# A change to a kernel

A Trainium2 kernel in Tile. Each change is traced through the code before it is run; then its result is given, and at the end why.

## The inputs

From the reference program:

~~~python
D_MODEL = 1024
BATCH = 1
SEQ = 1024
DEPTH = 1
HEAD_DIM = 64
DIFF_HEADS = 4
DIFF_WIDTH = DIFF_HEADS * 2 * HEAD_DIM
NSA_HEADS = 8
NSA_KV_HEADS = 2
NSA_GROUP = NSA_HEADS // NSA_KV_HEADS
NSA_WIDTH = NSA_HEADS * HEAD_DIM
NSA_KV_WIDTH = NSA_KV_HEADS * HEAD_DIM
CMP_BLOCK = 32
CMP_STRIDE = 16
CMP_HIDDEN = 128
SEL_BLOCK = 64
SEL_TOPN = 16
WINDOW = 512
N_GATES = 3 * NSA_HEADS
Q_BLOCK = 128
SEL_Q_BLOCK = 32
MIX_WIDTH = DIFF_WIDTH + NSA_WIDTH
D_FF = -(-8 * D_MODEL // (3 * 256)) * 256
N_ALIBI = DIFF_HEADS + NSA_HEADS
LN_EPS = 1e-5
RMS_EPS = 1e-5
NEG_INF = -1e30
DEEPNORM_ALPHA = (2.0 * DEPTH) ** 0.25
DEEPNORM_BETA = (8.0 * DEPTH) ** -0.25
OFF_DQ = 0
OFF_DK = OFF_DQ + DIFF_WIDTH
OFF_DV = OFF_DK + DIFF_WIDTH
OFF_NQ = OFF_DV + DIFF_WIDTH
OFF_CK = OFF_NQ + NSA_WIDTH
OFF_CV = OFF_CK + NSA_KV_WIDTH
OFF_SK = OFF_CV + NSA_KV_WIDTH
OFF_SV = OFF_SK + NSA_KV_WIDTH
OFF_WK = OFF_SV + NSA_KV_WIDTH
OFF_WV = OFF_WK + NSA_KV_WIDTH
N_IN = OFF_G + N_GATES
~~~

The reference program's inputs, by name, type and shape:

~~~text
x: float32 [1, 1024, 1024]
w_in: float32 [1, 1024, 2840]
diff_lq1: float32 [1, 64]
diff_lk1: float32 [1, 64]
diff_lq2: float32 [1, 64]
diff_lk2: float32 [1, 64]
diff_subln_g: float32 [1, 128]
cmp_pe_k: float32 [1, 32, 64]
cmp_w1_k: float32 [1, 2048, 128]
cmp_w2_k: float32 [1, 128, 64]
cmp_pe_v: float32 [1, 32, 64]
cmp_w1_v: float32 [1, 2048, 128]
cmp_w2_v: float32 [1, 128, 64]
w_out: float32 [1, 1024, 1024]
ln1_g: float32 [1, 1024]
ln1_b: float32 [1, 1024]
w_gate: float32 [1, 1024, 2816]
w_up: float32 [1, 1024, 2816]
w_down: float32 [1, 2816, 1024]
ln2_g: float32 [1, 1024]
ln2_b: float32 [1, 1024]
~~~

## The kernel

This version passes the check below. Parts that the changes do not touch are left out, as marked.

~~~python
import math
from contextlib import ExitStack
import numpy as np
import concourse.bass as bass
import concourse.tile as tile
from concourse import mybir
from concourse.masks import make_identity
from concourse._compat import with_exitstack
F32 = mybir.dt.float32
F32R = mybir.dt.float32r
AF = mybir.ActivationFunctionType
ALU = mybir.AluOpType
AX = mybir.AxisListType
P = 128
T = 1024
DM = 1024
NB = T // P
KT = DM // P
DFF = 2816
NF = DFF // P
NCMP = 63
WIN_BLOCKS = 5
AHEAD = 1.25
BACK_LATER = 60
FILL_LATER = 2000
BIG = 1.0e30
ALPHA = float(np.float32(2.0 ** 0.25))
LAM_INIT = 0.8 - 0.6 * math.exp(-0.3 * 0)
SLOPES = [float(v) for v in (2.0 ** (-8.0 * (np.arange(12) + 1) / 12)).astype(np.float32)]
EPS = 1e-5
@with_exitstack
def layer_kernel(ctx: ExitStack, tc: tile.TileContext, xT, x, w_t, w_vg, w_dv, lam_in, subln,
                 pe, w1, w2, w_out, ln1, w_gate, w_up, w_down, ln2, out):
    nc = tc.nc
    const = ctx.enter_context(tc.tile_pool(name="const", bufs=1))
    big = ctx.enter_context(tc.tile_pool(name="big", bufs=8))
    slots = ctx.enter_context(tc.tile_pool(name="slots", bufs=1))
    psum = ctx.enter_context(tc.tile_pool(name="psum", bufs=1, space=bass.MemoryType.PSUM))
    dram = ctx.enter_context(tc.tile_pool(name="dram", bufs=1, space=bass.MemoryType.DRAM))
    def ps_s():
        return psum.tile([P, 512], F32, tag="S", name="psS", bufs=2)
    def ps_t():
        return psum.tile([P, 512], F32, tag="T", name="psT", bufs=3)
    def ps_o():
        return psum.tile([P, 512], F32, tag="O", name="psO", bufs=1)
    def ps_m():
        return psum.tile([P, 512], F32, tag="M", name="psM", bufs=2)
    def slot(n, dt=F32R):
        return slots.tile([P, 1024], dt, tag=f"slot{n}", name=f"slot{n}", bufs=1)
    def w_tile(dt=F32R):
        return slots.tile([P, 1024], dt, tag="w", name="w", bufs=5)
    mix_d = dram.tile([NB, P, KT, P], F32, name="mix_d")
    wo_d = dram.tile([2, 4, P, 1024], F32, name="wo_d")
    x1_d = dram.tile([NB, P, DM], F32, name="x1_d")
    a_d = dram.tile([NF // 2, 7, P, 512], F32, name="a_d")
    t_d = dram.tile([NF // 2, 7, P, 512], F32, name="t_d")
    def split(src, hi, lo, l_eng="dve"):
        nc.scalar.copy(hi, src)
        eng = nc.vector if l_eng == "dve" else nc.gpsimd
        eng.tensor_sub(lo, src, hi.bitcast(F32))
    def load_split(src, hi, lo, n=1024, l_eng="dve", land=None, pieces=1):
        raw = land or w_tile(F32)
        for k in range(pieces):
            cs = slice(k * n // pieces, (k + 1) * n // pieces)
            nc.sync.dma_start(raw[:, cs], src[:, cs])
            split(raw[:, cs], hi[:, cs], lo[:, cs], l_eng)
        return hi, lo
    def load_split_here(src, hi, lo, l_eng="dve", order=(0,)):
        n = 1024 // len(order)
        for k in order:
            raw = lo[:, k * n:(k + 1) * n].bitcast(F32)
            nc.sync.dma_start(raw, src[:, k * n:(k + 1) * n])
            split(raw, hi[:, k * n:(k + 1) * n], lo[:, k * n:(k + 1) * n], l_eng)
        return hi, lo
    def w_tiles():
        lo = w_tile()
        return w_tile(), lo
    def big_tile(dt=F32R):
        return big.tile([P, 2, 1024], dt, tag="big", name="big")
    def big_tiles():
        t = big_tile()
        return [t[:, 0, :], t[:, 1, :]]
    def mm3(acc, ah, al, bh, bl, first, last, more=False):
        nc.tensor.matmul(acc, lhsT=ah, rhs=bh, start=first, stop=False, skip_group_check=more)
        nc.tensor.matmul(acc, lhsT=ah, rhs=bl, start=False, stop=False, skip_group_check=more)
        nc.tensor.matmul(acc, lhsT=al, rhs=bh, start=False, stop=last, skip_group_check=more)
    ident = const.tile([P, P], F32, name="ident")
    make_identity(nc, ident)
    mhalf = const.tile([P, 8], F32, name="mhalf")
    nc.gpsimd.memset(mhalf, -0.5)
    def rsqrt(dst, src, mul):
        n = src.shape[-1]
        nc.gpsimd.tensor_scalar(dst, src, mul, EPS, op0=ALU.mult, op1=ALU.add)
        nc.gpsimd.tensor_tensor(dst, dst, mhalf[:, :n], op=ALU.pow)
    xs = {}
    def load_x(hf, kp, pieces=1):
        xs[hf, kp] = load_split(xT[hf, kp], *big_tiles(), land=slot((0, 1, 6, 7)[kp], F32), pieces=pieces)
    def x_at(k, t0, n):
        hf, c = divmod(t0, 512)
        c += (k % 2) * 512
        return [v[:, c:c + n] for v in xs[hf, k // 2]]
    with ExitStack() as ctx_a:
        pa = ctx_a.enter_context(tc.tile_pool(name="pa", bufs=1))
        def small(shape, tag, bufs, dt=F32):
            return pa.tile(shape, dt, tag=tag, name=tag, bufs=bufs)
        def proj_rows(parts, n, i, ps):
            for wh, wl, k0, nk in parts:
                for kk in range(nk):
                    k = k0 + kk
                    mm3(ps[:, :n], *x_at(k, i * P, P), wh[:, kk * n:(kk + 1) * n], wl[:, kk * n:(kk + 1) * n],
                        k == 0, k == KT - 1)
                    yield 0.33
        def move(dst, src):
            nc.sync.dma_start(dst.bitcast(F32), src.bitcast(F32))
        def evac_k(out):
            def f(hf, ps):
                cs = slice(hf * 512, (hf + 1) * 512)
                for g in range(2):
                    own = slice(g * 64, g * 64 + 64)
                    other = slice(64 - g * 64, 128 - g * 64)
                    nc.scalar.copy(out[g][own, cs], ps[own])
                    nc.vector.tensor_sub(out[g][other, cs], ps[own], out[g][own, cs].bitcast(F32))
            return f
        def evac_q(q, scale, ps):
            nc.scalar.activation(q[0][:, 0:512], ps, AF.Copy, scale=scale)
            nc.vector.scalar_tensor_tensor(q[0][:, 512:1024], ps, scale, q[0][:, 0:512].bitcast(F32),
                                           op0=ALU.mult, op1=ALU.subtract)
            move(q[1][0:64, :], q[0][64:128, :])
            move(q[1][64:128, :], q[0][64:128, :])
            move(q[0][64:128, :], q[0][0:64, :])
        w2s = const.tile([P, 2, 64], F32, name="w2s")
        pes = const.tile([P, 2, 16], F32, name="pes")
        kcc = [const.tile([P, 64], F32R, name=f"kcc{g}") for g in range(2)]
        vcc = [const.tile([P, P], F32R, name=f"vcc{g}") for g in range(2)]
# ... lines 135 to 180 left out
        def evac_c(A):
            def f(hf, ps):
                for g in range(2):
                    src = ps[g * 64:g * 64 + 64]
                    c0 = hf * 512
                    nc.scalar.copy(A[g][0:64, c0:c0 + 512], src)
                    if hf == 0:
                        nc.vector.tensor_copy(A[g][64:128, 0:511], src[:, 1:512])
                    else:
                        nc.vector.tensor_copy(A[g][64:128, 511:1023], src)
            return f
        dsel = pa.tile([P, 1024], F32, tag="dsel", name="dsel", bufs=1)
        dwin = pa.tile([P, 640], F32, tag="dwin", name="dwin", bufs=1)
        qscale = pa.tile([P, 12], F32, tag="qscale", name="qscale", bufs=1)
        valid = pa.tile([P, 8], F32, tag="valid", name="valid", bufs=1)
        lam = pa.tile([P, 4], F32, tag="lam", name="lam", bufs=1)
        g08 = pa.tile([P, 1], F32, tag="g08", name="g08", bufs=1)
        gates = pa.tile([P, 8, 24], F32, tag="gates", name="gates", bufs=1)
        def masks():
# ... lines 200 to 223 left out
            nc.vector.tensor_sub(lam[:, 0:1], lam[:, 3:4], lam[:, 2:3])
            nc.vector.tensor_scalar(lam[:, 0:1], lam[:, 0:1], -LAM_INIT, None, op0=ALU.add)
            nc.sync.dma_start(g08, subln)
            nc.vector.tensor_scalar(g08, g08, 1.0 - LAM_INIT, None, op0=ALU.mult)
        def q_of(qt, i, a):
            q = qt[1 + i // 4][a]
            c = (i % 4) * P
            return q[:, c:c + P], q[:, 512 + c:512 + c + P]
        def scores(q, k, k0, width, dist, slope, m, t):
            n = (width + 511) // 512
            w = width // n
            for h in range(n):
                ps = ps_s()
                ks = slice(k0 + h * w, k0 + (h + 1) * w)
                nc.tensor.matmul(ps[:, :w], lhsT=q[0], rhs=k[:, ks], start=True, stop=False)
                nc.tensor.matmul(ps[:, :w], lhsT=q[1], rhs=k[:, ks], start=False, stop=True)
                if h == 0 and n == 2:
                    m0 = pa.tile([P, 1], F32, tag="m0", name="m0", bufs=4)
                nc.vector.tensor_tensor_reduce(out=t[:, h * w:(h + 1) * w], in0=ps[:, :w],
                                               in1=dist[:, h * w:(h + 1) * w], scale=slope,
                                               scalar=3.0e38 if h == 0 else m0, op0=ALU.add, op1=ALU.min,
                                               accum_out=m if h == n - 1 else m0)
        def t_tiles(width):
            if width <= 512:
                t = pa.tile([P, 1024], F32, tag="t", name="t", bufs=6)
                return [t[:, 0:512], t[:, 512:1024]]
            return [pa.tile([P, 1024], F32, tag="t", name="t", bufs=6) for _ in range(2)]
        def exps(t, width, m, r):
            nc.scalar.activation(t[:, :width], t[:, :width], AF.Exp, bias=m, scale=-1.0, accum_out=r)
        def pt_tile():
            return pa.tile([P, 1024], F32R, tag="pt", name="pt", bufs=3)
        def transposed(srcs, rows=P):
            tp = ps_t()
            for n, s in enumerate(srcs):
                nc.tensor.transpose(tp[:rows, n * P:(n + 1) * P], s, ident)
            w = len(srcs) * P
            pt = pt_tile().rearrange("p (h n) -> p h n", h=2)
            if rows == P:
                split(tp[:, :w], pt[:, 0, :w], pt[:, 1, :w])
            else:
                nc.scalar.copy(pt[0:rows, 0, :w], tp[0:rows, :w])
                nc.vector.tensor_sub(pt[rows:2 * rows, 0, :w], tp[0:rows, :w], pt[0:rows, 0, :w].bitcast(F32))
            return pt
        def nsa_units(p, qt, K, V):
            g = p // 2
# ... lines 269 to 271 left out
            def cmp_front(hf):
                pc = pa.tile([P, 2, 4, 64], F32, tag="pc", name="pc", bufs=2)
                ps = ps_s()
                for a in range(2):
                    for i4 in range(4):
                        q = q_of(qt, hf * 4 + i4, a)
                        o = ps[:, (a * 4 + i4) * 64:(a * 4 + i4 + 1) * 64]
                        nc.tensor.matmul(o, lhsT=q[0], rhs=kcc[g], start=True, stop=False)
                        nc.tensor.matmul(o, lhsT=q[1], rhs=kcc[g], start=False, stop=True)
                st = small([P, 3, 2, 4], "cst", 2)
                nc.scalar.copy(pc.rearrange("p a i n -> p (a i n)"), ps)
                nc.gpsimd.affine_select(pc, pc, pattern=[[0, 2], [P, 4], [-16, 64]], base=hf * 512 - 31,
                                        channel_multiplier=1, compare_op=ALU.is_ge, fill=BIG)
# ... lines 285 to 340 left out
        def diff_units(h, qt, kd, V):
            slope = SLOPES[h]
            state = {}
            def make(i):
                hf, i4 = divmod(i, 4)
                width = (i + 1) * P
                ts = []
                def front():
                    m = small([P, 2], "m", 4)
                    if i4 == 0:
                        state["r0", hf] = small([P, 4], "r0", 2)
                    r0, r1 = state["r0", hf][:, i4:i4 + 1], small([P, 1], "r1", 4)
                    ts.extend(t_tiles(width))
                    for c in range(2):
                        scores(q_of(qt, i, c), kd[c], 0, width, dsel[:, 1024 - width:], slope, m[:, c:c + 1], ts[c])
                        exps(ts[c], width, m[:, c:c + 1], r1 if c else r0)
                    nc.vector.reciprocal(r1, r1)
                    nc.vector.scalar_tensor_tensor(r1, r0, lam[:, 0:1], r1, op0=ALU.mult, op1=ALU.mult)
                    cut = width * 5 // 8
                    nc.vector.scalar_tensor_tensor(ts[0][:, :cut], ts[1][:, :cut], r1, ts[0][:, :cut],
                                                   op0=ALU.mult, op1=ALU.add)
                    nc.gpsimd.tensor_scalar(ts[1][:, cut:width], ts[1][:, cut:width], r1, None, op0=ALU.mult)
                    nc.gpsimd.tensor_add(ts[0][:, cut:width], ts[0][:, cut:width], ts[1][:, cut:width])
                def back(fill):
                    if i4 == 0:
                        state["orow"] = small([P, 4, P], "od", 2)
                        state["ss"] = small([P, 4], "ss", 2)
                    orow, ss = state["orow"], state["ss"]
                    po = ps_o()
                    for j4 in range(0, i + 1, 4):
                        js = range(j4, min(j4 + 4, i + 1))
                        pt = transposed([ts[0][:, j * P:(j + 1) * P] for j in js])
                        for n, j in enumerate(js):
                            v = V[j // 2][:, (j % 2) * 512 + (h % 2) * 256:(j % 2) * 512 + (h % 2 + 1) * 256]
                            nc.tensor.matmul(po[:, :256], lhsT=pt[:, 0, n * P:(n + 1) * P], rhs=v,
                                             start=(j == 0), stop=False)
                            nc.tensor.matmul(po[:, :256], lhsT=pt[:, 1, n * P:(n + 1) * P], rhs=v,
                                             start=False, stop=(j == i))
                        fill((j4 + len(js)) / (i + 1))
                    tmp = small([P, P], "ms", 2)
                    nc.scalar.copy(tmp, po[:, 128:256])
                    nc.vector.tensor_add(orow[:, i4, :], po[:, 0:128], tmp)
                    nc.scalar.activation(tmp, orow[:, i4, :], AF.Square, accum_out=ss[:, i4:i4 + 1])
                    if i4 == 3:
                        late.append(lambda: finish(orow, ss, state["r0", hf]))
                def finish(orow, ss, r0):
                    nc.vector.tensor_mul(r0, r0, r0)
                    nc.vector.tensor_scalar(r0, r0, EPS, None, op0=ALU.mult)
                    nc.vector.scalar_tensor_tensor(ss, ss, 1.0 / P, r0, op0=ALU.mult, op1=ALU.add)
                    nc.gpsimd.tensor_tensor(ss, ss, mhalf[:, :4], op=ALU.pow)
                    nc.vector.tensor_mul(orow, orow, ss.unsqueeze(2).to_broadcast([P, 4, P]))
                    tp = ps_t()
                    for n in range(4):
                        nc.tensor.transpose(tp[:, n * P:(n + 1) * P], orow[:, n, :], ident)
                    for n in range(2):
                        md = small([P, 256], "tmp", 3)
                        nc.scalar.activation(md, tp[:, n * 256:(n + 1) * 256], AF.Copy, scale=g08)
                        b = hf * 4 + n * 2
                        nc.sync.dma_start(mix_d[b:b + 2, :, h, :].rearrange("i p t -> p i t"),
                                          md.rearrange("p (i t) -> p i t", t=P))
                return front, back, 2.0 * (i + 1) + 1
            return [make(i) for i in range(NB)]
        def proj_steps(w, hf, done):
            ps = ps_m()
            for k in range(KT):
                ks = slice(k * P, (k + 1) * P)
                mm3(ps, w[0][:, ks], w[1][:, ks], *x_at(k, hf * 512, 512), k == 0, k == KT - 1)
                yield 0.65
            done(hf, ps)
        def k_fill(n, where, out, halves=(0, 1)):
            def steps():
                if 0 in halves:
                    out.extend([slot(m) for m in where])
                    out.append(load_split(w_t[n], *w_tiles(), l_eng="pool", pieces=2))
                for hf in halves:
                    yield from proj_steps(out[2], hf, evac_k(out))
            return steps, 5.2 * len(halves)
        def q_tile():
            return pa.tile([P, 1024], F32R, tag="q", name="q", bufs=4)
        def q_fill(n, hf, qt, tiles=w_tiles):
            def steps():
                if hf == 0:
                    qt.append(load_split(w_t[n], *tiles(), l_eng="pool", pieces=2))
                w = qt[0]
                def done(_, ps):
                    q = [q_tile() for _ in range(2)]
                    evac_q(q, qscale[:, n - 4:n - 3], ps)
                    qt.append(q)
                yield from proj_steps(w, hf, done)
            return steps, 5.2
        def dv_fill(pair, where, out, blocks):
            def steps():
                parts = [(*load_split(w_dv[pair, :, kk, :], *w_tiles(), l_eng="pool", pieces=2), 4 * kk, 4) for kk in range(2)]
                for i in blocks:
                    if i % 2 == 0:
                        out.append(slot(where[i // 2]))
                    ps = ps_m()
                    yield from proj_rows(parts, 256, i, ps)
                    dst = out[i // 2][:, (i % 2) * 512:(i % 2 + 1) * 512].rearrange("p (h s e) -> p h s e", h=2, s=2)
                    split(ps[:, :256].rearrange("p (h e) -> p h e", h=2), dst[:, :, 0, :], dst[:, :, 1, :])
            return steps, 2.61 * len(blocks)
        acc, wo, lnp = [None] * NB, {}, []
        def wo_copy(nh):
            def steps():
                for kp in range(KT // 2):
                    nc.sync.dma_start(wo_d[nh, kp], w_out[nh, kp])
                    yield 0.0
            return steps, 0.0
        def wo_fill(nh):
            def steps():
                for kp in range(KT // 2):
                    wo[nh, kp] = load_split_here(wo_d[nh, kp], *big_tiles(), l_eng="pool", order=(0, 1))
                yield 0.0
            return steps, 0.0
        mix_rows = {}
        def out_start(i):
            acc[i] = slot((8, 9, 10, 11, 4, 2, 3, 5)[i], F32)
            nc.sync.dma_start(acc[i], x[i * P:(i + 1) * P, :])
            mix_rows[i] = load_split_here(mix_d[i].rearrange("p k t -> p (k t)"), *w_tiles(),
                                           "dve" if i < 4 else "pool", order=(1, 0))
        def out_half(i, nh, ps):
            m = mix_rows[i]
            cs = slice(nh * 512, (nh + 1) * 512)
            for k in (4, 5, 6, 7, 0, 1, 2, 3):
                ks = slice(k * P, (k + 1) * P)
                ws = slice((k % 2) * 512, (k % 2 + 1) * 512)
                w = wo[nh, k // 2]
                mm3(ps, m[0][:, ks], m[1][:, ks], w[0][:, ws], w[1][:, ws], k == 4, k == 3)
                yield 0.65
            nc.vector.scalar_tensor_tensor(acc[i][:, cs], acc[i][:, cs], ALPHA, ps, op0=ALU.mult, op1=ALU.add)
        def norm1(i, **kw):
            layer_norm(acc[i], **kw)
            nc.sync.dma_start(x1_d[i], acc[i])
        def out_fill(i, normed):
            def steps():
                out_start(i)
                for nh in range(2):
                    yield from out_half(i, nh, ps_m())
                if normed:
                    norm1(i)
            return steps, 10.4
        def norm_params(src):
            lnp[:] = [slot(0, F32), slot(1, F32)]
            for n in range(2):
                nc.sync.dma_start(lnp[n], src[n].unsqueeze(0).to_broadcast([P, DM]))
        def layer_norm(y, store=None, vector_only=False, st=None):
            if st is None:
                st = norm_stats(y, None, 1)
            norm_stats(y, st, 0)
            mv = const.tile([P, 4], F32, tag="mv", name="mv", bufs=2)
            nc.vector.bn_aggr(mv[:, 0:2], st)
            rsqrt(mv[:, 2:3], mv[:, 1:2], 1.0)
            if vector_only:
                for hf in range(2):
                    cs = slice(hf * 512, (hf + 1) * 512)
                    nc.vector.scalar_tensor_tensor(y[:, cs], y[:, cs], mv[:, 0:1], lnp[0][:, cs],
                                                   op0=ALU.subtract, op1=ALU.mult)
                    nc.vector.scalar_tensor_tensor(y[:, cs], y[:, cs], mv[:, 2:3], lnp[1][:, cs],
                                                   op0=ALU.mult, op1=ALU.add)
                    if store is not None:
                        nc.sync.dma_start(store[:, cs], y[:, cs])
                return
            nc.vector.tensor_scalar(mv[:, 3:4], mv[:, 0:1], mv[:, 2:3], -1.0, op0=ALU.mult, op1=ALU.mult)
            nc.scalar.activation(y, y, AF.Identity, bias=mv[:, 3:4], scale=mv[:, 2:3])
            nc.gpsimd.tensor_mul(y, y, lnp[0])
            nc.vector.tensor_add(y, y, lnp[1])
            if store is not None:
                nc.sync.dma_start(store, y)
        def norm_stats(y, st, hf):
            if st is None:
                st = const.tile([P, 2, 6], F32, tag="st", name="st", bufs=4)
            nc.vector.bn_stats(st[:, hf, :], y[:, hf * 512:(hf + 1) * 512])
            return st
        def ln_fill(rows):
            def steps():
                norm_params(ln1)
                for i in rows:
                    norm1(i)
                yield 0.0
            return steps, 0.0
        def t_tile(dt=F32R):
            return pa.tile([P, 1024], dt, tag="t", name="t", bufs=6)
# ... lines 523 to 534 left out
        w3.append(load_split(w_t[2], t_tile(), t_tile(), land=slot(9, F32), l_eng="pool", pieces=2))
# ... lines 536 to 542 left out
        A = [[t_tile(F32) for _ in range(2)] for _ in range(2)]
        K = [[slot(0), slot(1)], []]
# ... lines 545 to 556 left out
        vd = [[], []]
        first_q = q_fill(4, 0, qn[0], lambda: [q_tile(), q_tile()])[0]()
        next(first_q)
        parts = []
# ... lines 561 to 568 left out
        V = [[slot(n) for n in sl] for sl in ((2, 3), (4, 5))]
        for i in range(NB):
            if i == 3:
                for c in range(2):
                    compress_out(c, gelu[c])
            ps = ps_t()
            for _ in proj_rows(parts, 280, i, ps):
                pass
            for n in range(4):
                kind, g = divmod(n, 2)
                dst = V[kind][g][:, i * P:(i + 1) * P]
                split(ps[:, n * 64:(n + 1) * 64], dst[:, 0:64], dst[:, 64:128])
            nc.scalar.activation(gates[:, i, :], ps[:, 256:280], AF.Exp, scale=-1.0)
        nc.vector.tensor_scalar(gates, gates, 1.0, None, op0=ALU.add)
        nc.vector.reciprocal(gates, gates)
        for h in range(8):
            nc.vector.tensor_mul(gates[:, :, 3 * h], gates[:, :, 3 * h], valid)
        def nsa(p):
            return lambda: nsa_units(p, qn[p], K[p // 2], [V[0][p // 2], V[1][p // 2]])
        made = {}
        def diff(h, first=0, last=NB):
            def f():
                if h not in made:
                    made[h] = diff_units(h, qd[h], kd[h], vd[h // 2])
                return made[h][first:last]
            return f
        def qf(p, hf):
            return q_fill(4 + p, hf, qn[p])
        def kf(hf):
            return k_fill(3, (6, 7), K[1], (hf,))
        def qdf(h, hf, tiles=w_tiles):
            return q_fill(8 + 2 * h, hf, qd[h], tiles)
        def kdf(h, hf):
            return k_fill(9 + 2 * h, ((0, 1), (2, 4))[h % 2], kd[h], (hf,))
        def dvf(pair, blocks):
            return dv_fill(pair, ((8, 9, 10, 11), (6, 7, 3, 5))[pair], vd[pair], blocks)
        held = []
        def finish_held():
            while held:
                held.pop(0)()
        def held_fill():
            def steps():
                tc.cur_priority -= FILL_LATER
                finish_held()
                tc.cur_priority += FILL_LATER
                yield 0.0
            return steps, 0.0
        phases = [
            (nsa(0), [qf(0, 1), kf(0), qf(1, 0), kf(1)], 1, 0, 1),
            (nsa(1), [qf(1, 1), dvf(0, range(8)), wo_copy(0), qf(2, 0)], 1, 0, 1),
            (nsa(2), [qf(2, 1), kdf(0, 0), wo_copy(1), qf(3, 0), kdf(0, 1)], 1, 0, 1),
            (nsa(3), [qf(3, 1), kdf(1, 0), qdf(0, 0), kdf(1, 1)], 1, 0, 1),
            (diff(0), [qdf(0, 1), dvf(1, range(4)), qdf(1, 0)], 1, 0, 1),
            (diff(1), [qdf(1, 1), dvf(1, range(4, 8)), kdf(2, 0), kdf(2, 1), qdf(2, 0)], 1, 0, 1),
            (diff(2, 0, 4), [kdf(3, 0), kdf(3, 1), qdf(3, 0)], 0, 0, 2),
            (diff(3, 0, 4), [qdf(2, 1)], 0, 0, 2),
            (diff(2, 4), [wo_fill(0), qdf(3, 1), wo_fill(1), held_fill(), out_fill(0, False), out_fill(1, False)], 0, 0, 2),
            (diff(3, 4), [ln_fill((0, 1)), out_fill(2, True), out_fill(3, True)], 0, 0, 2),
        ]
        pending = []
        def finish_unit(pump):
            held.extend(late)
            late.clear()
            if pending:
                back, base, size = pending.pop(0)
                tc.cur_priority += BACK_LATER
                back(lambda part: pump and pump(base + part * size))
                tc.cur_priority -= BACK_LATER
            finish_held()
        for make, fillers, due, after, look in phases:
            units = make()
            total = sum(u[2] for u in units[:-1])
            due_cost = sum(f[1] for f in fillers[:due])
            rate = sum(f[1] for f in fillers) / total if after == 0 else sum(f[1] for f in fillers[due:]) / (total - after)
            queue = [f[0] for f in fillers]
            run = {"gen": None, "spent": 0.0, "closed": 0}
            def pump(at, first=0):
                if after:
                    goal = due_cost * min(1.0, at / after) + max(0.0, at - after) * rate
                else:
                    goal = at * rate * AHEAD
                while run["spent"] < goal or run["closed"] < first:
                    if run["gen"] is None:
                        if not queue:
                            return
                        run["gen"] = queue.pop(0)()
                    tc.cur_priority += FILL_LATER
                    c = next(run["gen"], None)
                    tc.cur_priority -= FILL_LATER
                    if c is None:
# ... lines 659 to 675 left out
    pb = ctx.enter_context(tc.tile_pool(name="pb", bufs=1, reuse_waits="tile"))
    LO, HI = slice(0, 512), slice(512, 1024)
    def x_tile(name):
        return [pb.tile([P, 4, 512], F32R, tag=name, name=name)]
    def x_big():
        return [big_tile().rearrange("p a (b n) -> p (a b) n", n=512)]
    def x_slots(n):
        return [w_tile().rearrange("p (k n) -> p k n", n=512) for _ in range(n)]
    X = {n: (x_tile(f"x{n}h"), x_tile(f"x{n}l")) for n in ("11", "21")}
    def x_put(name, i, rows):
        tp = ps_t()
        for k in range(4):
            nc.tensor.transpose(tp[:, k * P:(k + 1) * P], rows[:, k * P:(k + 1) * P], ident)
        src = tp.rearrange("p (k t) -> p k t", t=P)
        h, l = X[name]
        n = 4 // len(h)
        cs = slice((i % 4) * P, (i % 4 + 1) * P)
        for j in range(len(h)):
            split(src[:, j * n:(j + 1) * n], h[j][:, :, cs], l[j][:, :, cs])
    def half_tile(n):
        return pb.tile([P, 512], F32, tag=f"half{n}", name=f"half{n}")
    def x_sums(i):
        b11, b21 = acc[i - 4][:, LO], acc[i - 4][:, HI]
        b12, b22 = acc[i][:, LO], acc[i][:, HI]
        t3, t2 = half_tile(2 * (i % 2)), half_tile(2 * (i % 2) + 1)
        nc.vector.tensor_sub(b11, b12, b11)
        nc.vector.tensor_sub(t3, b22, b12)
        x_put("T3", i, t3)
        nc.vector.tensor_sub(t2, b22, b11)
        x_put("T2", i, t2)
        nc.gpsimd.tensor_sub(b21, b21, t2)
    def out_half_now(i, nh, ps):
        for _ in out_half(i, nh, ps):
            pass
    for i in (4, 5):
        out_start(i)
    for i in range(4):
        x_put("11", i, acc[i][:, LO])
        x_put("21", i, acc[i][:, HI])
        if i == 2:
            for nh in range(2):
                out_half_now(4, nh, ps_s())
            norm1(4)
    for n in ("T3", "T2"):
        X[n] = (x_tile(f"x{n}h"), x_tile(f"x{n}l"))
    for nh in range(2):
        out_half_now(5, nh, ps_m())
    x_sums(4)
    norm1(5)
    for i in (6, 7):
        out_start(i)
        out_half_now(i, 0, ps_s())
    x_sums(5)
    X["22"] = (x_big(), x_big())
    out_half_now(6, 1, ps_m())
    norm1(6)
    for i in (4, 5):
        x_put("22", i, acc[i][:, HI])
    out_half_now(7, 1, ps_m())
    x_sums(6)
    norm1(7, vector_only=True)
    x_put("22", 6, acc[6][:, HI])
    turns = {"banks": 0, "gate": 0}
    def banks():
        turns["banks"] += 1
        return [ps_s(), ps_s(), ps_m(), ps_m()] if turns["banks"] % 2 else [ps_o(), ps_t(), ps_t(), ps_t()]
    def product(bank, op, name, more=False):
        for k in range(4):
            n = 4 // len(X[name][0])
            bh, bl = (t[k // n][:, k % n, :] for t in X[name])
            ks = slice(k * P, (k + 1) * P)
            mm3(bank, op[0][:, ks], op[1][:, ks], bh, bl, not more and k == 0, k == 3, more)
    def one_op(n, src):
        t = slot(n)
        split(src, t[:, LO], t[:, HI])
        return t[:, LO], t[:, HI]
    def two_ops(raw):
        t = big_tiles()
        split(raw, *t)
        return [[v[:, part] for v in t] for part in (LO, HI)]
    def gate_up(u, w, f, sa):
        raw1, raw2 = slot((6, 7)[u % 2], F32), slot(0, F32) if u % 2 else w_tile(F32)
        nc.sync.dma_start(raw1, w[f])
        nc.sync.dma_start(raw2, w[f + 1])
        a11, a12, a21, a22 = raw1[:, LO], raw1[:, HI], raw2[:, LO], raw2[:, HI]
        c11, c12, c21, u_ = banks()
        places = (5, 10, 9) if u == 1 else (4, 2, 3)
        o11, o12 = two_ops(raw1)
        product(c11, o11, "11")
        nc.scalar.copy(sa, c11)
        product(c11, o12, "21", True)
        yield c11
        sb, sc = half_tile(2), half_tile(3)
        nc.vector.tensor_sub(a21, a11, a21)
        o3 = one_op(places[0], a21)
        yield
        nc.vector.tensor_sub(a21, a22, a21)
        nc.vector.tensor_add(a11, a21, a11)
        nc.vector.tensor_sub(a12, a12, a21)
        o1, o4 = two_ops(raw1)
        o2 = one_op(places[1], a21)
        o22 = one_op(places[2], a22)
        product(c21, o3, "T3")
        nc.scalar.copy(sb, c21)
        product(c12, o1, "T1")
        nc.scalar.copy(sc, c12)
        nc.gpsimd.tensor_add(sb, sb, sc)
        product(c12, o4, "22", True)
        product(u_, o2, "T2")
        nc.vector.tensor_add(sa, u_, sa)
        nc.gpsimd.tensor_add(sb, sb, sa)
        nc.vector.tensor_add(sc, c12, sa)
        product(c21, o22, "T4", True)
        nc.vector.tensor_add(sa, c21, sa)
        yield (c11, sc), (sa, sb)
    def gate_tile():
        turns["gate"] += 1
        return slot((1, 8, 5)[(turns["gate"] - 1) % 3], F32)
    def down_weights(p):
        f1, f2 = slot(11, F32), slot(9, F32)
        nc.sync.dma_start(f1, w_down[2 * p])
        nc.sync.dma_start(f2, w_down[2 * p + 1])
        for n, t in ((0, f1[:, LO]), (1, f2[:, LO]), (2, f2[:, HI])):
            nc.sync.dma_start(t_d[p, n], t)
        nc.vector.tensor_sub(f1[:, HI], f2[:, HI], f1[:, HI])
        nc.vector.tensor_add(f1[:, LO], f1[:, HI], f1[:, LO])
        nc.vector.tensor_sub(f2[:, HI], f2[:, HI], f1[:, LO])
        nc.vector.tensor_sub(f2[:, LO], f2[:, LO], f1[:, LO])
        for n, t in ((1, f2[:, HI]), (2, f1[:, LO]), (3, f1[:, HI]), (4, f2[:, LO])):
            nc.sync.dma_start(t_d[p, 2 + n], t)
    def hidden_operands(p, g):
        a11, a21, a12, a22 = g[0][:, LO], g[0][:, HI], g[1][:, LO], g[1][:, HI]
        q0, q1 = slot(10, F32), slot(11, F32)
        nc.sync.dma_start(a_d[p, 0], a11)
        nc.sync.dma_start(a_d[p, 1], a12)
        nc.sync.dma_start(a_d[p, 2], a22)
        nc.vector.tensor_sub(a21, a11, a21)
        nc.vector.tensor_sub(q0[:, LO], a22, a21)
        nc.vector.tensor_add(q0[:, HI], q0[:, LO], a11)
        nc.vector.tensor_sub(q1[:, LO], a12, q0[:, LO])
        for n, t in ((3, a21), (2, q0[:, LO]), (1, q0[:, HI]), (4, q1[:, LO])):
            nc.sync.dma_start(a_d[p, 2 + n], t)
    for p in range(NF // 2):
        f = 2 * p
        g = [gate_tile() for _ in range(2)]
        gate, up = gate_up(f, w_gate, f, half_tile(0)), gate_up(f + 1, w_up, f, half_tile(1))
        next(gate)
        if p == 0:
            x_sums(7)
            X["T1"] = (x_big(), x_big())
            next(up)
        next(gate)
        if p == 0:
            for i in range(4, 8):
                x_put("T1", i, acc[i - 4][:, LO])
            x_put("22", 7, acc[7][:, HI])
            X["T4"] = (x_slots(2), x_slots(2))
            for i in range(4):
                x_put("T4", i, acc[i][:, HI])
        for t, cs in zip(g, next(gate)):
            for c, part in zip(cs, (LO, HI)):
                nc.scalar.activation(t[:, part], c, AF.Silu)
        if p > 0:
            next(up)
            down_weights(p - 1)
        next(up)
        cu = next(up)
        for n in range(2):
            for c, part in zip(cu[n], (LO, HI)):
                eng = nc.vector if (n, part) == (0, LO) else nc.gpsimd
                eng.tensor_mul(g[n][:, part], c, g[n][:, part])
        hidden_operands(p, g)
    down_weights(NF // 2 - 1)
    A_AT = {1: 0, 2: 1, 4: 2, 5: 3, 6: 4, 7: 5, 3: 6}
    B_AT = {1: 0, 2: 1, 3: 2, 5: 3, 6: 4, 7: 5, 4: 6}
    n_step = [0]
    X_TAGS = ["x11h", "x11l", "x21h", "x21l", "xT3h", "xT3l", "xT2h", "xT2l"]
    PLACES = X_TAGS[:6] + ["big"] * 4 + X_TAGS[6:] + ["big"] * 4
    def place():
        n_step[0] += 1
        return PLACES[(n_step[0] - 1) % len(PLACES)]
    def down_operand(n, p, where):
        op = big_tile() if where == "big" else pb.tile([P, 2, 1024], F32R, tag=where, name="op")
        raw = op[:, 1, :].bitcast(F32)
        nc.sync.dma_start(raw[:, LO], a_d[p, A_AT[n]])
        nc.sync.dma_start(raw[:, HI], t_d[p, B_AT[n]])
        split(raw, op[:, 0, :], op[:, 1, :])
        return op
    def mm_down(bank, op, j, first, last, more):
        js = slice(j * P, (j + 1) * P)
        mm3(bank, op[:, 0, js], op[:, 1, js], op[:, 0, HI], op[:, 1, HI], first, last, more)
    NP = NF // 2
    def down(n, bs, more=False):
        for p in range(NP):
            op = down_operand(n, p, place())
            for j in range(4):
                mm_down(bs[j], op, j, not more and p == 0, p == NP - 1, more)
    def halves(*n):
        return [t[:, part] for t in [slot(k, F32) for k in n] for part in (LO, HI)]
    def residual(i, t):
        acc[i] = t
        nc.sync.dma_start(t, x1_d[i])
    def add_to(i, part, src):
        dst = acc[i][:, part]
        nc.vector.scalar_tensor_tensor(dst, dst, ALPHA, src, op0=ALU.mult, op1=ALU.add)
    us, ws = halves(5, 9), halves(10, 11)
    bs = banks()
    down(1, bs)
    for j in range(4):
        nc.scalar.copy(us[j], bs[j])
        residual(j, slot((2, 4, 3, 6)[j], F32))
    down(2, bs, True)
    for j in range(4):
        add_to(j, LO, bs[j])
    bs = banks()
    down(6, bs)
    for j in range(4):
        nc.vector.tensor_add(us[j], bs[j], us[j])
        residual(j + 4, w_tile(F32))
    norm_params(ln2)
    bs = banks()
    down(5, bs)
    for j in range(4):
        nc.vector.tensor_add(ws[j], bs[j], us[j])
    down(3, bs, True)
    for j in range(4):
        add_to(j, HI, bs[j])
        nc.gpsimd.tensor_add(acc[j][:, HI], acc[j][:, HI], us[j])
        layer_norm(acc[j], out[j * P:(j + 1) * P, :])
    bs = banks()
    ops = []
    for p in range(NP):
        op = down_operand(7, p, X_TAGS[p % 8])
        for j in range(4):
            mm_down(bs[j], op, j, p == 0, p == NP - 1, False)
        ops.append(down_operand(4, p, "big" if p < 8 else X_TAGS[p - 5]))
    st = []
    for j in range(4):
        add_to(j + 4, HI, bs[j])
        nc.vector.tensor_add(acc[j + 4][:, HI], acc[j + 4][:, HI], ws[j])
        add_to(j + 4, LO, bs[j])
        nc.vector.tensor_add(acc[j + 4][:, LO], acc[j + 4][:, LO], us[j])
        st.append(norm_stats(acc[j + 4], None, 1))
    bs = banks()
    for j in range(4):
        for p, op in enumerate(ops):
            mm_down(bs[j], op, j, p == 0, p == NP - 1, False)
        dst = acc[j + 4][:, LO]
        nc.vector.tensor_add(dst, dst, bs[j])
        layer_norm(acc[j + 4], out[(j + 4) * P:(j + 5) * P, :], vector_only=True, st=st[j])
def _cols(w, start, n):
    return w[:, start:start + n].reshape(KT, P, n).transpose(1, 0, 2)
def _layout(inputs):
# ... lines 929 to 931 left out
    OFF_DQ, OFF_DK, OFF_DV, OFF_NQ = 0, 512, 1024, 1536
    OFF_CK, OFF_CV, OFF_SK, OFF_SV, OFF_WK, OFF_WV, OFF_G = 2048, 2176, 2304, 2432, 2560, 2688, 2816
# ... lines 934 to 941 left out
    w_dv = np.stack([_cols(w, OFF_DV + 256 * n, 256).reshape(P, 2, 1024) for n in range(2)])
# ... lines 943 to 946 left out
    tiles = lambda m: m.reshape(KT, P, NF, P).transpose(2, 1, 0, 3).reshape(NF, P, KT * P)
# ... lines 948 to 965 left out
def kernel(**inputs):
# ... lines 967 to 970 left out
    for name, a in _layout(inputs).items():
        a = np.ascontiguousarray(a)
        arrays[f"in_{name}_dram"] = a
        args.append(nc.dram_tensor(f"in_{name}_dram", a.shape, mybir.dt.from_np(a.dtype), kind="ExternalInput").ap())
    args.append(nc.dram_tensor("out_0_dram", (T, DM), F32, kind="ExternalOutput").ap())
# ... lines 976 to 980 left out
~~~

## The check

Each version is built for the chip and then run in the instruction-level simulator with its race detector on. The run must end, and the outputs must be finite and agree with the reference within bounds. A version can fail by a data race, a semaphore race, a deadlock, NaN or inf, wrong values, a read of memory that it has not written, or a refusal by the build. The simulator fills memory that was never written with NaN and refuses most reads of bytes that still belong to an earlier tile. Tile gives a tile its slot at its first write; tiles of one tag take their slots in the order in which the code first writes them, while other ready work may be reordered; a deadlock over slots is found when the kernel is built.

## Change 1, to the kernel above

~~~diff
--- before.py
+++ after.py
@@ -250,8 +250,16 @@
             return [pa.tile([P, 1024], F32, tag="t", name="t", bufs=6) for _ in range(2)]
         def exps(t, width, m, r):
             nc.scalar.activation(t[:, :width], t[:, :width], AF.Exp, bias=m, scale=-1.0, accum_out=r)
-        def pt_tile():
-            return pa.tile([P, 1024], F32R, tag="pt", name="pt", bufs=3)
+        def pt_tile(dt=F32R):
+            return pa.tile([P, 1024], dt, tag="pt", name="pt", bufs=3)
+        def transposed_whole(srcs):
+            tp = ps_t()
+            for n, s in enumerate(srcs):
+                nc.tensor.transpose(tp[:, n * P:(n + 1) * P], s, ident)
+            w = len(srcs) * P
+            pt = pt_tile(F32)
+            nc.scalar.copy(pt[:, :w], tp[:, :w])
+            return pt
         def transposed(srcs, rows=P):
             tp = ps_t()
             for n, s in enumerate(srcs):
@@ -369,18 +377,15 @@
                     po = ps_o()
                     for j4 in range(0, i + 1, 4):
                         js = range(j4, min(j4 + 4, i + 1))
-                        pt = transposed([ts[0][:, j * P:(j + 1) * P] for j in js])
+                        pt = transposed_whole([ts[0][:, j * P:(j + 1) * P] for j in js])
                         for n, j in enumerate(js):
-                            v = V[j // 2][:, (j % 2) * 512 + (h % 2) * 256:(j % 2) * 512 + (h % 2 + 1) * 256]
-                            nc.tensor.matmul(po[:, :256], lhsT=pt[:, 0, n * P:(n + 1) * P], rhs=v,
-                                             start=(j == 0), stop=False)
-                            nc.tensor.matmul(po[:, :256], lhsT=pt[:, 1, n * P:(n + 1) * P], rhs=v,
-                                             start=False, stop=(j == i))
+                            c = (j % 4) * 256 + (h % 2) * P
+                            nc.tensor.matmul(po[:, :P], lhsT=pt[:, n * P:(n + 1) * P], rhs=V[j // 4][:, c:c + P],
+                                             start=(j == 0), stop=(j == i))
                         fill((j4 + len(js)) / (i + 1))
                     tmp = small([P, P], "ms", 2)
-                    nc.scalar.copy(tmp, po[:, 128:256])
-                    nc.vector.tensor_add(orow[:, i4, :], po[:, 0:128], tmp)
-                    nc.scalar.activation(tmp, orow[:, i4, :], AF.Square, accum_out=ss[:, i4:i4 + 1])
+                    nc.vector.tensor_copy(orow[:, i4, :], po[:, :P])
+                    nc.scalar.activation(tmp, po[:, :P], AF.Square, accum_out=ss[:, i4:i4 + 1])
                     if i4 == 3:
                         late.append(lambda: finish(orow, ss, state["r0", hf]))
                 def finish(orow, ss, r0):
@@ -432,12 +437,11 @@
             def steps():
                 parts = [(*load_split(w_dv[pair, :, kk, :], *w_tiles(), l_eng="pool", pieces=2), 4 * kk, 4) for kk in range(2)]
                 for i in blocks:
-                    if i % 2 == 0:
-                        out.append(slot(where[i // 2]))
+                    if i % 4 == 0:
+                        out.append(slot(where[i // 4], F32))
                     ps = ps_m()
                     yield from proj_rows(parts, 256, i, ps)
-                    dst = out[i // 2][:, (i % 2) * 512:(i % 2 + 1) * 512].rearrange("p (h s e) -> p h s e", h=2, s=2)
-                    split(ps[:, :256].rearrange("p (h e) -> p h e", h=2), dst[:, :, 0, :], dst[:, :, 1, :])
+                    nc.scalar.copy(out[i // 4][:, (i % 4) * 256:(i % 4 + 1) * 256], ps[:, :256])
             return steps, 2.61 * len(blocks)
         acc, wo, lnp = [None] * NB, {}, []
         def wo_copy(nh):
@@ -479,8 +483,10 @@
                 if normed:
                     norm1(i)
             return steps, 10.4
-        def norm_params(src):
+        def norm_params(src, after=None):
             lnp[:] = [slot(0, F32), slot(1, F32)]
+            if after is not None:
+                not_before(after, *lnp)
             for n in range(2):
                 nc.sync.dma_start(lnp[n], src[n].unsqueeze(0).to_broadcast([P, DM]))
         def layer_norm(y, store=None, vector_only=False, st=None):
@@ -601,7 +607,7 @@
         def kdf(h, hf):
             return k_fill(9 + 2 * h, ((0, 1), (2, 4))[h % 2], kd[h], (hf,))
         def dvf(pair, blocks):
-            return dv_fill(pair, ((8, 9, 10, 11), (6, 7, 3, 5))[pair], vd[pair], blocks)
+            return dv_fill(pair, ((8, 9), (6, 7))[pair], vd[pair], blocks)
         held = []
         def finish_held():
             while held:
@@ -619,9 +625,9 @@
             (nsa(2), [qf(2, 1), kdf(0, 0), wo_copy(1), qf(3, 0), kdf(0, 1)], 1, 0, 1),
             (nsa(3), [qf(3, 1), kdf(1, 0), qdf(0, 0), kdf(1, 1)], 1, 0, 1),
             (diff(0), [qdf(0, 1), dvf(1, range(4)), qdf(1, 0)], 1, 0, 1),
-            (diff(1), [qdf(1, 1), dvf(1, range(4, 8)), kdf(2, 0), kdf(2, 1), qdf(2, 0)], 1, 0, 1),
+            (diff(1), [qdf(1, 1), kdf(2, 0), kdf(2, 1), qdf(2, 0)], 1, 0, 1),
             (diff(2, 0, 4), [kdf(3, 0), kdf(3, 1), qdf(3, 0)], 0, 0, 2),
-            (diff(3, 0, 4), [qdf(2, 1)], 0, 0, 2),
+            (diff(3, 0, 4), [qdf(2, 1), dvf(1, range(4, 8))], 0, 0, 2),
             (diff(2, 4), [wo_fill(0), qdf(3, 1), wo_fill(1), held_fill(), out_fill(0, False), out_fill(1, False)], 0, 0, 2),
             (diff(3, 4), [ln_fill((0, 1)), out_fill(2, True), out_fill(3, True)], 0, 0, 2),
         ]
@@ -724,17 +730,17 @@
     norm1(5)
     for i in (6, 7):
         out_start(i)
-        out_half_now(i, 0, ps_s())
+    for nh in range(2):
+        out_half_now(6, nh, ps_s())
     x_sums(5)
-    X["22"] = (x_big(), x_big())
-    out_half_now(6, 1, ps_m())
     norm1(6)
-    for i in (4, 5):
-        x_put("22", i, acc[i][:, HI])
-    out_half_now(7, 1, ps_m())
+    for nh in range(2):
+        out_half_now(7, nh, ps_m())
     x_sums(6)
     norm1(7, vector_only=True)
-    x_put("22", 6, acc[6][:, HI])
+    X["22"] = (x_big(), x_big())
+    for i in (4, 5, 6):
+        x_put("22", i, acc[i][:, HI])
     turns = {"banks": 0, "gate": 0}
     def banks():
         turns["banks"] += 1
@@ -821,9 +827,9 @@
         gate, up = gate_up(f, w_gate, f, half_tile(0)), gate_up(f + 1, w_up, f, half_tile(1))
         next(gate)
         if p == 0:
+            next(up)
             x_sums(7)
             X["T1"] = (x_big(), x_big())
-            next(up)
         next(gate)
         if p == 0:
             for i in range(4, 8):
@@ -837,7 +843,9 @@
                 nc.scalar.activation(t[:, part], c, AF.Silu)
         if p > 0:
             next(up)
-            down_weights(p - 1)
+            if p == 2:
+                down_weights(0)
+            down_weights(p)
         next(up)
         cu = next(up)
         for n in range(2):
@@ -845,7 +853,6 @@
                 eng = nc.vector if (n, part) == (0, LO) else nc.gpsimd
                 eng.tensor_mul(g[n][:, part], c, g[n][:, part])
         hidden_operands(p, g)
-    down_weights(NF // 2 - 1)
     A_AT = {1: 0, 2: 1, 4: 2, 5: 3, 6: 4, 7: 5, 3: 6}
     B_AT = {1: 0, 2: 1, 3: 2, 5: 3, 6: 4, 7: 5, 4: 6}
     n_step = [0]
@@ -872,8 +879,12 @@
                 mm_down(bs[j], op, j, not more and p == 0, p == NP - 1, more)
     def halves(*n):
         return [t[:, part] for t in [slot(k, F32) for k in n] for part in (LO, HI)]
-    def residual(i, t):
+    def not_before(src, *tiles):
+        for t in tiles:
+            nc.vector.tensor_copy(t[:, 0:1], src[:, 0:1])
+    def residual(i, t, after):
         acc[i] = t
+        not_before(after, t)
         nc.sync.dma_start(t, x1_d[i])
     def add_to(i, part, src):
         dst = acc[i][:, part]
@@ -883,7 +894,7 @@
     down(1, bs)
     for j in range(4):
         nc.scalar.copy(us[j], bs[j])
-        residual(j, slot((2, 4, 3, 6)[j], F32))
+        residual(j, slot((2, 4, 3, 6)[j], F32), us[j])
     down(2, bs, True)
     for j in range(4):
         add_to(j, LO, bs[j])
@@ -891,8 +902,8 @@
     down(6, bs)
     for j in range(4):
         nc.vector.tensor_add(us[j], bs[j], us[j])
-        residual(j + 4, w_tile(F32))
-    norm_params(ln2)
+        residual(j + 4, w_tile(F32), us[j])
+    norm_params(ln2, us[3])
     bs = banks()
     down(5, bs)
     for j in range(4):
~~~

### Trace

1. The diff in order.
- `pt_tile(dt)`, `transposed_whole`: one F32 tile of tag `pt`, one `ps_t()` bank, one scalar copy.
- `back`: one matmul per j over 128 columns, `V[j // 4]` with column `(j % 4) * 256 + (h % 2) * P`. Square now reads `po`.
- `dv_fill`: four blocks per F32 slot, one scalar copy in place of a split.
- `norm_params(src, after)`: optional `not_before`.
- `dvf`: slots (8, 9) and (6, 7).
- `phases`: `dvf(1, range(4, 8))` moves from the `diff(1)` phase to the `diff(3, 0, 4)` phase, behind `qdf(2, 1)`.
- Tail of attention: `out_half_now` for 6 and 7 unsplit, `X["22"]` made later.
- FFN: `next(up)` before `x_sums(7)`; `down_weights(p)` inside the loop, `down_weights(0)` at p == 2.
- `not_before`, `residual(i, t, after)`: a one-column write ahead of the DMA.

2. `transposed_whole` and its matmul. `tp` is [128, 512]; w is at most 512, and `pt` has 1024 columns. The matmul has `pt` F32 as lhsT and `V[j // 4]` F32 as rhs, since `slot(where[i // 4], F32)` is F32. Both come from SBUF and output goes to PSUM, so engine and memory are legal. Start is at j == 0 and stop at j == i: for i = 0 one matmul has both; for i = 5, j = 0 starts and j = 5 stops; for i = 7, j = 7 stops. `transposed` keeps other users such as the nsa code (partly left out).

3. Do the V columns agree with the writer? Writer: block i at `(i % 4) * 256`, 256 columns, two heads of 128. Reader: j = 0, h = 2 gives column 0 of V[0]; j = 5, h = 3 gives 256 + 128 = 384 of V[1]; j = 7, h = 1 gives 768 + 128 = 896 up to 1024. They match. The weights are `_cols(w, OFF_DV + 256 * n, 256)`, a pair of heads side by side. Closed.

4. `back`'s end: `tensor_copy(orow[:, i4, :], po[:, :P])` on Vector and Square on Scalar both read `po`. Could two engines meet in one PSUM bank? The Trainium skill's page on PSUM says that reads by two engines in one bank and quadrant collide. Tile serializes any same-bank pair of engines within a tensor, so the two reads are ordered. `tmp` is written only as a by-product.

5. Slots 8 and 9 for pair 0, 6 and 7 for pair 1. Slots 6 and 7 belong to `K[1]` through `kf`, which `nsa(2)` and `nsa(3)` read. `dvf(1, range(4))` in the `diff(0)` phase makes slot 6 after those phases are emitted, apart from a pending back. Slot 7 comes at i = 4. The units 0 to 3 of `diff(2)` and `diff(3)` read only `V[0]`, so the later block group still comes before the first reader, unit 4 of `diff(2, 4)`, provided the queue of a phase is drained (pump's end is left out).

6. The moved `dvf(1, range(4, 8))` also reads `xs[1, *]` in `big`. `wo_fill(0)` and `wo_fill(1)` take big tiles in the next phase, after it, so the emitted order leaves no reader of x behind them except `qdf(3, 1)`, which precedes `wo_fill(1)` and reads only hf 1. The allocation lines of `xs` are left out; the change does not touch them.

7. What does the moved filler need from tag `w`, with `bufs=5`? `dv_fill` runs `load_split(..., *w_tiles(), ...)` twice with no `land`, so each takes raw, hi and lo, first written in that order: the DMA writes raw, `nc.scalar.copy(hi, src)` writes hi from raw, the subtract writes lo. The two hi/lo pairs stay in `parts` for all blocks. The peak inside the filler alone is hi1, lo1, raw2, hi2, lo2 = 5, all of the tag. So no other `w` tile may be live across it.

8. Is any live? Walk the emitted order of `w` users.
- `diff(0)` phase: `qdf(0, 1)` ends qd[0]'s weights, then `dvf(1, range(4))` starts with 0 live, peak 5; then `qdf(1, 0)` leaves 2.
- `diff(1)` phase, before the change: `qdf(1, 1)` ends those 2, `dvf` had 0 live. Now `kdf(2, 0)` loads 3, `kdf(2, 1)` ends its pair, `qdf(2, 0)` leaves 2 live.
- `diff(2, 0, 4)`: `kdf(3, 0)` has 2 + 3 = 5, fits; after `kdf(3, 1)` the live ones are qd[2]'s 2. `qdf(3, 0)` has 2 + 3 = 5, fits, and leaves 4: the pairs of qd[2] and qd[3].
- `diff(3, 0, 4)`: `qdf(2, 1)` reads qd[2][0] last, leaving 2: the hi and lo of qd[3].
- Next is `dvf(1, range(4, 8))`, with those 2 still live.

9. Who still reads qd[3]'s pair? In `q_fill`, `if hf == 0: qt.append(load_split(w_t[n], *tiles(), ...))`, with `tiles` defaulting to `w_tiles`, and then `w = qt[0]` in both halves. `qdf(3, 1)` is in the `diff(2, 4)` phase behind `wo_fill(0)`. Its matmuls are the last readers, so the two slots are released only after them.

10. The filler by hand, slots of `w`: qd3.hi, qd3.lo occupied.
- raw1: third slot. hi1: fourth. lo1: fifth. After both pieces raw1 is released: 4 live.
- raw2: takes raw1's slot: 5 live.
- hi2: its first write is `nc.scalar.copy(hi, src)` reading raw2. No slot is free.
Which release could serve it? raw2 is freed only after that same copy has read it. hi1 and lo1 are read in `proj_rows` for blocks 4 to 7; block 4 reaches k = 4 with `parts[1]`, which is hi2 and lo2, and block 7's reads of hi1 come later in the code, into a `ps_m()` tile of its own. qd3's pair needs `qdf(3, 1)`.

11. Could the scheduler run `qdf(3, 1)` ahead, since other ready work may be reordered? Its matmuls follow block 4 to 7's in the code, but that alone does not forbid reordering. Its `ps_m()` tile does: tag `M` has `bufs=2` and its tiles get first writes in code order. `qdf(3, 1)`'s `ps` comes after the four `ps_m()` of blocks 4 to 7, so it needs blocks 4, 5, 6 and 7 to have had their first writes, with blocks 4 and 5 already drained to leave a bank. Blocks 4 and 5 cannot finish without hi2. The first two occupy both M banks and stay there. The circle is hi2 -> qd3's release -> an M bank -> block 4 finished -> hi2.

12. Step 7's count is checked against the passing code: its tightest points are exactly 5 (among them `dvf` with 0 live, `kdf(3, 0)` and `qdf(3, 0)` with 2 live), consistent with the count. The new total wanted is 2 + 5 = 7 against 5. How pump paces the fillers does not matter, since `queue.pop(0)` keeps their order.

13. Remaining places.
- `next(up)` before `x_sums(7)`: `up` writes `c11` in tag O and `sa` in `half_tile(1)`, while `x_sums(7)` uses halves 2 and 3; its `x_put` uses T banks, not yet first-written by `up`. Nothing closes on itself.
- `down_weights`: p = 1 does 1, p = 2 does 0 and 2, p = 10 does 10: all 11 rows of `t_d` written before `down`.
- `not_before` is called after its definition wherever `after` is given; `norm_params(ln1)` passes none. Its column is overwritten by the ordered DMA.
- `X["22"]` now follows the last `out_half_now`, so the wo tiles can be released.

14. Weighing: the arithmetic and indices hold, and no unordered access was found. The slot circle at `dvf(1, range(4, 8))` is there on every schedule and is met while slots are being assigned. The forecast is a deadlock over tag `w`, reported when the kernel is built.

Verdict before the run: it deadlocks (chance of passing: 4 in 100).

### Result

The version deadlocked.

~~~text
DeadlockException: Deadlock detected!
Tile slot6_8251 (needed by I-8253, InstDMACopy from kernel.py::764) is waiting for a slot of tag 'slot6' (without tag= or offset=, a tile's tag is its name) of pool 'slots' (bufs=1); all of that tag's slots are held by slot6_5500.
Tile slot2_7818 (needed by I-7819, InstDMACopy from kernel.py::462) is waiting for a slot of tag 'slot2' (without tag= or offset=, a tile's tag is its name) of pool 'slots' (bufs=1); all of that tag's slots are held by slot2_6462.
Tile slot4_7808 (needed by I-7809, InstDMACopy from kernel.py::462) is waiting for a slot of tag 'slot4' (without tag= or offset=, a tile's tag is its name) of pool 'slots' (bufs=1); all of that tag's slots are held by slot4_6463.
Tile big_7104 (needed by I-7105, InstDMACopy from kernel.py::72) is waiting for a slot of tag 'big' (without tag= or offset=, a tile's tag is its name) of pool 'big' (bufs=8); all of that tag's slots are held by big_156, big_161, big_166, big_171, big_7044, big_7051, big_7058, big_7065.
Tile psM_6862 (needed by I-6863, InstMatmult from kernel.py::84) is waiting for a slot of tag 'M' of pool 'psum' (bufs=2); all of that tag's slots are held by psM_6807, psM_6833.
Tile w_6798 (needed by I-6801, InstTensorCopy from kernel.py::58) is waiting for a slot of tag 'w' (without tag= or offset=, a tile's tag is its name) of pool 'slots' (bufs=5); all of that tag's slots are held by w_6579, w_6580, w_6788, w_6789, w_6799.
Tile slot0_8288 (needed by I-8290, InstDMACopy from kernel.py::765) is waiting for a slot of tag 'slot0' (without tag= or offset=, a tile's tag is its name) of pool 'slots' (bufs=1); all of that tag's slots are held by slot0_7483.
Tile psO_7217 (needed by I-7225, InstMatmult from kernel.py::383) is waiting for a slot of tag 'O' of pool 'psum' (bufs=1); all of that tag's slots are held by psO_7032.
[cut]
~~~

## Trying a fix

Steps 8 to 10 found it: w_6798 is hi2, w_6579 and w_6580 are qd[3]'s pair, w_6788 and w_6789 the first dv pair, w_6799 raw2. psM_6862 closes step 11's circle. The repair must keep qd[3]'s pair off tag w; slots 10 and 11 are freed.

~~~diff
--- before.py
+++ after.py
@@ -627,5 +627,5 @@
             (diff(0), [qdf(0, 1), dvf(1, range(4)), qdf(1, 0)], 1, 0, 1),
             (diff(1), [qdf(1, 1), kdf(2, 0), kdf(2, 1), qdf(2, 0)], 1, 0, 1),
-            (diff(2, 0, 4), [kdf(3, 0), kdf(3, 1), qdf(3, 0)], 0, 0, 2),
+            (diff(2, 0, 4), [kdf(3, 0), kdf(3, 1), qdf(3, 0, lambda: (slot(10), slot(11)))], 0, 0, 2),
             (diff(3, 0, 4), [qdf(2, 1), dvf(1, range(4, 8))], 0, 0, 2),
             (diff(2, 4), [wo_fill(0), qdf(3, 1), wo_fill(1), held_fill(), out_fill(0, False), out_fill(1, False)], 0, 0, 2),
~~~

With qd[3]'s hi and lo in slots 10 and 11, the filler starts with no live w tile and peaks at 5 of 5. acc[2] and acc[3] take those slots in fillers emitted behind qdf(3, 1), so no new circle shows. The risks are a left-out user of slots 10 or 11 and a fault in the reordered tail or FFN that this deadlock hid; the printed counts there fit. Chance of passing: 83 in 100.

The patched version passed the check.

The pass confirms that with `qd[3]`'s pair in slots 10 and 11 the moved filler fits tag `w`; the patched version was not run on a chip. The patch cures the fault for the check. It keeps every part of the change and gives up early use of those slots: `acc[2]` and `acc[3]` wait for `qdf(3, 1)`. The filler still peaks at 5 of 5. Keeping that pair off tag `w` is one repair and not the only possible one, although the text before the run says that the repair must do so: moving the filler back behind `qdf(1, 1)` would also start it with no live `w` tile, but was not tested.

## Why change 1 failed

The deciding rule comes from the checker's statement: tiles of one tag are first written in code order, in `bufs` slots, and a deadlock over slots is found when the kernel is built.

Before the change `dvf(1, range(4, 8))` stood behind `qdf(1, 1)`, where no weight pair was live in tag `w`, so its peak of 5 fitted `bufs=5`.

On a chip. The build stops while the instructions are being ordered, so no program exists and nothing reaches a chip.

The trace in hindsight. The forecast was right, and steps 8 to 10 decided it: the order of `w` users leaves two tiles live, and the fifth slot goes to raw2 while hi2 waits.

Step 11 is too low in one count: "with blocks 4 and 5 already drained to leave a bank". After four first writes in two banks, a fifth M tile needs three of them drained. The circle stands all the same, since already the third tile waits.

The sum of 7 in step 12 recounts correctly. Step 5 rested on the unprinted end of `pump`. The first build stopped before the doubts of steps 2 to 6 and 13 could all be tested. The patched version keeps all those lines and passed, so the check found no second fault in them.

To carry over. When a filler is moved to another place in a queue, list the tiles of its tag that earlier fillers keep live for later ones, and add its own peak, including the raw tile held while its halves are written. If the sum is above `bufs`, check whether the fillers that would release those tiles can run first, or whether they need a slot of any tag, here a PSUM bank, that the moved filler holds.
